# A change to a kernel

A Trainium2 kernel in raw Bass. Each change is traced through the code before it is run; then its result is given, and at the end why.

## The inputs

From the reference program:

~~~python
D_MODEL = 2048
BATCH = 1
SEQ = 256
DEPTH = 1
CHUNK = 64
D_MIX = D_MODEL
NORM_EPS = 1e-6
DSA_WIDTH = D_MIX // 2
DSA_HEAD_DIM = 128
DSA_HEADS = DSA_WIDTH // DSA_HEAD_DIM
IDX_HEADS = 16
IDX_DIM = 64
TOPK_MAX = 256
ROPE_THETA = 10000.0
RWKV_WIDTH = D_MIX - DSA_WIDTH
RWKV_HEAD_DIM = 64
RWKV_HEADS = RWKV_WIDTH // RWKV_HEAD_DIM
DECAY_LORA = 64
AICL_LORA = 64
GATE_LORA = 160
GN_EPS = 64e-5
N_GROUPS = 4
EXPERTS_PER_GROUP = 4
N_EXPERTS = N_GROUPS * EXPERTS_PER_GROUP
TOP_K_IN_GROUP = 2
D_EXPERT = 512
DSA_SPLITS = (DSA_WIDTH, DSA_WIDTH, DSA_WIDTH, IDX_HEADS * IDX_DIM, IDX_DIM, IDX_HEADS)
RWKV_SPLITS = (RWKV_WIDTH, DECAY_LORA, RWKV_WIDTH, RWKV_WIDTH, AICL_LORA, GATE_LORA)
DSA_COLS = sum(DSA_SPLITS)
RWKV_COLS = sum(RWKV_SPLITS)
IN_COLS = DSA_COLS + RWKV_COLS
A_HEADS = 8
A_EXPAND = 128
A_HEAD_V = 128
A_WIDTH = A_HEADS * A_EXPAND
A_CHUNK = 16
B_GROUPS = ((128, 1), (512, 4), (2048, 16))
B_HEADS_PER_GROUP = 4
B_HEAD_DIM = 64
C_WIDTH = 768
def setup_inputs(seed=0):
    out = dict(first_inputs(seed))
    for name, value in second_inputs(seed + 1).items():
        if name != "x":
            out[name + "_2"] = value
    return out
def setup_inputs(seed=0):
    import zlib
    import numpy as np
    out = dict(_drawn_inputs(seed))
    spreads = {}
    factors = {'q_gain': 7.277,
     'k_gain': 8.0,
     'k_k': 22.336,
     'k_a': 3.0,
     'ln_x_w': 6.824,
     'ln_x_b': 26.91,
     'b_route_group': 8.0,
     'b_route_expert': 29.315,
     'rel_bias_2': 49.662,
     'mix_norm_pre_2': 5.194,
     'mix_norm_post_2': 86.251,
     'b_gate_2': 37.926,
     'hgrn_norm_w_2': 53.989,
     'conv_b_2': 64.0,
     'conv_ln_g_2': 200.0,
     'conv_ln_b_2': 200.0,
     'mlp_norm_pre_2': 21.656,
     'mlp_norm_post_2': 88.651,
     'g_ffn': 4.797}
    for name, (base, spread) in spreads.items():
        noise = np.random.default_rng([zlib.crc32(name.encode()), seed]).standard_normal(out[name].shape)
        drawn = base * np.exp(spread * noise) if base else spread * noise
        out[name] = __import__('jax').numpy.asarray(drawn.astype(out[name].dtype))
    for name, factor in factors.items():
        out[name] = (out[name] * factor).astype(out[name].dtype)
    return out
~~~

## The kernel

This version passes the check below. Parts that the changes do not touch are left out, as marked.

~~~python
from contextlib import ExitStack
import numpy as np
import concourse.bass as bass
from concourse import mybir
F32 = mybir.dt.float32
F32R = mybir.dt.float32r
U32 = mybir.dt.uint32
ALU = mybir.AluOpType
ACT = mybir.ActivationFunctionType
AX = mybir.AxisListType
P = 128
D = 2048
S = 256
T = S // P
KT = D // P
# ... lines 16 to 21 stand in the diff
AW = NH * HD
RH, RN = 16, 64
# ... lines 24 to 33 left out
SLICES = 16
GH, GK = 8, 128
# ... lines 36 to 40 left out
CT = CW // P
# ... lines 42 to 65 left out
        block = u // (2 * h) == w // (2 * h)
# ... lines 67 to 109 left out
class Steps:
    def __init__(self, engine, sem):
        self.engine, self.sem, self.n = engine, sem, 0
    def __call__(self, ins):
        self.n += 1
        ins.then_inc(self.sem, 1)
        self.engine.wait_ge(self.sem, self.n)
        return ins
class Ring:
    def __init__(self, nc, sem, buf):
        self.buf = buf
        self.full = [sem(f"slot{i}_full") for i in range(RING)]
        self.free = [sem(f"slot{i}_free") for i in range(RING)]
# ... lines 123 to 126 left out
    def load(self, sp, slot, src, k, cols=NB, view=None):
        sp.wait_ge(self.free[slot], k)
        dst = (self.buf if view is None else view)[:, slot, :, 0:cols]
        sp.dma_start(dst, src).then_inc(self.full[slot], 16)
    def first(self, sp, src, slots=RING, begin=0, view=None):
        for j in range(begin, slots):
# ... lines 133 to 144 stand in the diff
            self.load(sp, j % slots, ap, base[j % slots] + (iters - 1) * per + j // slots + 1, ap.shape[-1])
        for n in range(slots):
            self.loads[n] = base[n] + iters * per
    def done(self, engine, j, i, body, slots=RING):
        engine.wait_ge(self.free[j % slots], i * (body // slots) + (self.uses[j % slots] + j // slots + 2))
    def used(self, iters, body, slots=RING):
        for n in range(slots):
            self.uses[n] += iters * body // slots
class Split:
    HALF = KC // 2
    def __init__(self, stage, ring, act, body, ready=None, slots=RING, width=NB, view=None, align=512):
        self.view = ring.buf if view is None else view
        self.ring, self.act, self.body, self.nc = ring, act, body, stage.chip.nc
        self.ready, self.slots = ready is not None, slots
# ... lines 159 to 165 left out
    def begin_scalar(self, sc, cols=lambda j: NB):
# ... lines 167 to 171 left out
    def begin_vector(self, ve, cols=lambda j: NB):
# ... lines 173 to 179 left out
    def begin_tensor(self, pe):
        pe.sem_inc(self.half_used, 2)
# ... lines 182 to 189 left out
    def chunks(self, make, engine, i, first, last, cols=lambda j: NB):
# ... lines 191 to 196 left out
    def done(self, engine, j, i=0):
        self.ring.done(engine, j, i, self.body, self.slots)
    def half_done(self, engine, j):
        engine.wait_ge(self.half_used, j + 3)
    def hi_half(self, sc, j, half, i, cols=NB):
        ring, slot = self.ring, j % self.slots
# ... lines 203 to 210 left out
    def hi(self, sc, j, i, cols=NB):
        for half in range(2):
            self.hi_half(sc, j, half, i, cols)
    def lo_half(self, ve, j, half, i, cols=NB):
# ... lines 215 to 218 left out
    def lo(self, ve, j, i, cols=NB):
        for half in range(2):
            self.lo_half(ve, j, half, i, cols)
    def use_half(self, pe, j, half, out, parts, k0, first, last, cols=NB, tiles=T, i=0):
# ... lines 223 to 233 left out
    def use(self, pe, j, i, out, parts, k0, first, last, cols=NB, tiles=T):
# ... lines 235 to 255 left out
class Chip:
    def __init__(self, nc, ctx, dram):
# ... lines 258 to 260 left out
        self.ring = Ring(nc, lambda n: ctx.enter_context(nc.semaphore(n)),
                         ctx.enter_context(nc.sbuf_tensor("ring", [P, RING, KC, NB], F32)))
        self.cols = ctx.enter_context(nc.sbuf_tensor("cols", [P, P], F32))
        self.warm = ctx.enter_context(nc.sbuf_tensor("warm", [P, 1], F32))
    def c(self, name):
        at, n = COL[name]
        return self.const[:, at:at + n]
    def warm_root(self):
        self.nc.scalar.activation(self.warm[:], self.c("ones")[:, 0:1], ACT.Sqrt)
class Stage:
    def __init__(self, chip, name):
        self.chip, self.name, self.ctx, self.sems = chip, name, ExitStack(), []
# ... lines 273 to 280 left out
    def sb(self, name, shape, dt=F32, align=32):
        return self.ctx.enter_context(self.chip.nc.sbuf_tensor(f"{self.name}_{name}", shape, dt, align_bytes=align))
    def sem(self, name):
        self.sems.append(self.chip.nc.alloc_semaphore(f"{self.name}_{name}"))
        return self.sems[-1]
    def steps(self, engine, name):
        return Steps(engine, self.sem(name))
CC = {}
# ... lines 289 to 291 left out
    CC[_k] = (_n, _r)
    _n += _r
NPAR = _n
def load_parameters(chip, x, y, sums, zero, first_weights):
    nc, ring, d = chip.nc, chip.ring, chip.dram
    with Stage(chip, "par") as st:
        rows = st.sb("rows", [P, P])
        loaded, rows_in, turned, cleared = (st.sem(n) for n in ("loaded", "rows_in", "turned", "cleared"))
# ... lines 300 to 302 left out
            def _(sp):
                src = d["x"][0].rearrange("(t p) n -> t p n", p=P)
                for t in range(T):
                    sp.dma_start(x[:, t], src[t]).then_inc(x_in[t], 16)
                ring.first(sp, first_weights, 3, 0, ring.packed(W1, FEW))
            @block.tensor
            def _(pe):
                for slot in range(RING):
                    pe.sem_inc(ring.free[slot], 1)
                pe.wait_ge(loaded, 16)
                pe.wait_ge(rows_in, 16 * len(CC))
                nc.tensor.transpose(chip.psum[:, 0, 0:NPAR], rows[0:NPAR, :],
                                    chip.c("ident")[0:NPAR, 0:NPAR]).then_inc(turned, 1)
            @block.vector
            def _(ve):
                nc.vector.memset(zero, 0.0).then_inc(cleared, 1)
                ve.wait_ge(turned, 1)
                nc.vector.tensor_copy(chip.cols[:, 0:NPAR], chip.psum[:, 0, 0:NPAR]).then_inc(cleared, 1)
            @block.scalar
            def _(sc):
                sc.dma_start(chip.const[:], d["consts"][:, 0:MAIN]).then_inc(loaded, 16)
                for name, (at, n) in CC.items():
                    src = d[name]
                    if name == "conv_b_2" or len(src.shape) == 2:
                        src = src.rearrange("a (r p) -> (a r) p", p=P)
                    sc.dma_start(rows[at:at + n, :], src).then_inc(rows_in, 16)
                sc.wait_ge(loaded, 16)
                chip.warm_root()
                for t in range(T):
                    sc.wait_ge(x_in[t], 16)
                    nc.scalar.activation(y[:, t], x[:, t], ACT.Square, accum_out=sums[:, t])
class Normed:
    def __init__(self, chip, st, x, y, sums, out, gain, shift=None):
        self.chip, self.x, self.y, self.sums, self.out, self.gain, self.shift = chip, x, y, sums, out, gain, shift
# ... lines 337 to 345 left out
        nc, step = self.chip.nc, Steps(ve, self.dve)
# ... lines 347 to 362 left out
    def leave_scalar(self, sc, q):
        g = 2 * q
        sc.wait_ge(self.turned, g + 1)
        for k in (2 * g, 2 * g + 1):
            ins = self.chip.nc.scalar.activation(self.out[:, k], self.bank(g)[:, k % 2 * S:(k % 2 + 1) * S], ACT.Identity,
                                                 scale=self.gain[:, k:k + 1],
                                                 bias=0.0 if self.shift is None else self.shift[:, k:k + 1])
# ... lines 370 to 395 left out
class Modulation:
    def __init__(self, chip, ctx):
        nc = chip.nc
        self.chip, self.used, self.loaded, self.left, self.start = chip, 0, 0, 0, 0
        self.row = ctx.enter_context(nc.sbuf_tensor("ada_row", [P, NB], F32))
        self.copied, self.stored = (ctx.enter_context(nc.semaphore(f"ada_{n}")) for n in ("copied", "stored"))
        at = CC["c_2"][0]
        self.c = lambda k: chip.cols[:, at + k:at + k + 1].broadcast_to([P, 32])
        self.bank = lambda part: chip.psum[:, 7]
    def source(self, i, j):
# ... lines 406 to 412 stand in the diff
    def spare_tick(self, j):
        return 9 + 15 * j // 4
    def spare_sync(self, sp):
        for j in range(self.SPARE):
            yield max(0, self.spare_tick(j - 2) + 1)
            if j >= 2:
                sp.wait_ge(self.spent, j - 1)
            sp.dma_start(self.tiles[j % 2], self.source(0, j)).then_inc(self.filled[j % 2], 16)
    def spare_tensor(self, pe):
        nc = self.chip.nc
        for j in range(self.SPARE):
# ... lines 424 to 427 left out
            if k == 0 and part:
                pe.wait_ge(self.copied, part)
            pe.wait_ge(self.filled[j % 2], 16 * (j // 2 + 1))
# ... lines 431 to 433 left out
            mm.then_inc(self.spent, 1)
    def spare_scalar(self, sc):
        for part in range(self.SPARE // KT):
            yield self.spare_tick(part * KT + KT - 1) + 1
            sc.wait_ge(self.spent, part * KT + KT)
            self.row_out(sc)
    def spared(self):
        self.used = self.loaded = self.SPARE
    def begin(self):
        ring = self.chip.ring
        self.loads, self.uses, self.start = list(ring.loads), list(ring.uses), self.loaded
        self.loaded += RING
    def end(self, upto):
        ring, n = self.chip.ring, (upto - self.start) // RING
        ring.loads, ring.uses = [x + n - 1 for x in self.loads], [x + n for x in self.uses]
    def load(self, sp, upto):
        for j in range(self.loaded, upto):
            self.chip.ring.load(sp, j % RING, self.source(0, 0), self.loads[j % RING] + (j - self.start) // RING)
            self.loaded += 1
    def use(self, pe, n):
        ring, nc = self.chip.ring, self.chip.nc
# ... lines 455 to 480 left out
def row(ap):
    return ap.partition_broadcast(P).rearrange("p a n -> p (a n)")
def rwkv(chip, mixT, x1, vt, bonus, ada):
    nc, d, bank = chip.nc, chip.dram, chip.psum
# ... lines 485 to 494 left out
    with Stage(chip, "rw") as st:
        cur = st.sb("cur", [P, T, CUR])
        sig_w, rate = (st.sb(n, [P, T, AW]) for n in ("sig_w", "rate"))
        kk, gate = (x1[:, t].rearrange("p (t n) -> p t n", t=T) for t in range(T))
# ... lines 499 to 542 left out
        with nc.Block() as block:
            @block.sync
            def _(sp):
# ... lines 546 to 556 left out
                sp.dma_start(rows[:, 0], row(d["k_k"])).then_inc(rows_in, 16)
                sp.dma_start(rows[:, 1], row(d["k_a"])).then_inc(rows_in, 16)
# ... lines 559 to 563 left out
                sp.dma_start(rows[:, 2], row(d["r_k"].rearrange("a h c -> a (h c)"))).then_inc(rk_in, 16)
# ... lines 565 to 571 stand in the diff
                nc.gpsimd.memset(low[LW:LW + 1, 0:2], 1.0).then_inc(ones_in, 1)
                po.wait_ge(masks_in, 16)
                eye = over(mask("rw_ident"), 1, SLOT)
                po.wait_ge(ready, 3)
                nc.gpsimd.tensor_copy(NT.rearrange("p (m n) -> p m n", n=H), eye).then_inc(nt_set, 1)
                po.wait_ge(bonus_made, 1)
                nc.gpsimd.tensor_copy(N_.rearrange("p (m n) -> p m n", n=H), eye).then_inc(n_set, 1)
                po.wait_ge(v_in, 48)
                step(nc.gpsimd.tensor_tensor(tall(v_prev), tall(v_prev), tall(v), ALU.subtract))
                step(nc.gpsimd.tensor_tensor(tall(v_prev), tall(v_prev), over(mu_v, 1, T), ALU.mult))
                nc.gpsimd.tensor_tensor(tall(v), tall(v), tall(v_prev), ALU.add).then_inc(v_ready, 1)
            @block.vector
            def _(ve):
# ... lines 585 to 592 left out
                ve.sem_inc(mixed, 1)
                ve.wait_ge(k_in, 48)
                shift(K0, AW)
                ve.wait_ge(rows_in, 32)
# ... lines 597 to 600 left out
                ve.sem_inc(asked, 1)
# ... lines 602 to 737 left out
            def _(pe):
# ... lines 739 to 801 left out
                for f in range(8):
# ... lines 803 to 809 stand in the diff
                        for cp in range(2):
# ... lines 811 to 937 left out
ORDER_OUT = [(0, 0), (0, 1), (1, 0), (1, 1), (0, 2), (0, 3), (1, 2), (1, 3)] + [(b, c) for b in (2, 3) for c in range(KC)]
def mix_output(chip, mixT, x1, vt, bonus, ada, weights, next_weights):
    nc, d, ring, bank = chip.nc, chip.dram, chip.ring, chip.psum
    body, turns_at, spare = len(ORDER_OUT), 3, 8
# ... lines 942 to 944 left out
    sq, gate, v = tall(x1[:, 0]), tall(x1[:, 1]), tall(vt[:])
# ... lines 946 to 952 stand in the diff
        norm, stat, newton = (st.sb(n, [P, T, RH]) for n in ("norm", "stat", "newton"))
        x_in, left, rows_in, dve, centred, squared, asked, rooted, ready, turned, moved = (
            st.sem(n) for n in ("x_in", "left", "rows_in", "dve", "centred", "squared", "asked", "rooted", "ready",
                                "turned", "moved"))
        with nc.Block() as block:
            @block.sync
            def _(sp):
                sp.dma_start(lnr[:, 0], row(d["ln_x_w"])).then_inc(rows_in, 16)
                sp.dma_start(lnr[:, 1], row(d["ln_x_b"])).then_inc(rows_in, 16)
                for j in range(body):
                    b, c = ORDER_OUT[j]
                    if j == spare:
                        sp.wait_ge(turned, 4)
                        sp.dma_start(x1[:], d["x"][0].rearrange("(t p) n -> p t n", p=P)).then_inc(x_in, 16)
                    ring.load(sp, j % FEW, weights(0, b * KC + c), ring.loads[j % FEW] + j // FEW + 1)
                    if j < spare:
                        s = spare_slot(j)
                        ring.load(sp, s, ada.source(0, j), ring.loads[s] + j // FEW + 1)
                for s in range(RING):
                    ring.loads[s] += (body if s < FEW else spare) // FEW
                ada.loaded += spare
                for s in (4, 5, 6, 7, 0, 1, 2, 3):
                    ring.load(sp, s, next_weights(0, s), ring.loads[s] + 1)
                    ring.loads[s] += 1
# ... lines 977 to 1025 left out
            def _(ve):
# ... lines 1027 to 1056 left out
                nc.vector.tensor_tensor(sq, y, gate, ALU.mult).then_inc(ready, 1)
# ... lines 1058 to 1072 left out
SLOTS = AT[3] + CAP[3]
PITCH, ALIGN = 280, 64
class RouteInputs:
# ... lines 1076 to 1080 left out
    def load(self, sp):
        w, b, d = self.w, self.b, self.d
        sp.dma_start(w[:, :, 0:NG], d["w_route_group"][0].rearrange("(k p) n -> p k n", p=P)).then_inc(self.w_in, 16)
        sp.dma_start(w[:, :, NG:], d["w_route_expert"][0].rearrange("(k p) n -> p k n", p=P)).then_inc(self.w_in, 16)
        sp.dma_start(b[:, 0:NG], row(d["b_route_group"])).then_inc(self.b_in, 16)
        sp.dma_start(b[:, NG:], row(d["b_route_expert"])).then_inc(self.b_in, 16)
        sp.dma_start(self.masks[:], d["consts"][:, RT0:NCONST]).then_inc(self.masks_in, 16)
def normed_parts(chip, name, x, y, parts, gain, ada, inputs):
    nc, bank = chip.nc, chip.psum
    with Stage(chip, name) as st:
# ... lines 1091 to 1093 left out
        groups = KT // 2
        src = lambda k: bank[:, k // 2 % 4, k % 2 * S:(k % 2 + 1) * S]
        with nc.Block() as block:
# ... lines 1097 to 1103 stand in the diff
                    nc.scalar.activation(y[:, t], x[:, t], ACT.Square, accum_out=mean[:, t:t + 1]).then_inc(summed, 1)
                root(nc, mean[:], scale[:], asked, rooted)
                for g in range(groups):
                    sc.wait_ge(turned, g + 1)
                    for k in (2 * g, 2 * g + 1):
                        ins = nc.scalar.activation(parts[0][:, k], src(k), ACT.Identity, scale=gain[:, k:k + 1])
                    ins.then_inc(hi_made, 1)
            @block.vector
            def _(ve):
                step = Steps(ve, dve)
                ve.wait_ge(summed, T)
                step(nc.vector.tensor_scalar(mean[:], mean[:], 1.0 / D, 1e-6, ALU.mult, ALU.add))
                inverse_root(nc, step, mean[:], scale[:], tmp[:], asked, rooted)
                for t in range(T):
                    nc.vector.tensor_scalar(y[:, t], x[:, t], scale[:, t:t + 1], None, ALU.mult).then_inc(scaled, 1)
                for g in range(groups):
                    ve.wait_ge(hi_made, g + 1)
                    for k in (2 * g, 2 * g + 1):
                        ins = nc.vector.scalar_tensor_tensor(parts[1][:, k], src(k), gain[:, k:k + 1],
                                                             parts[0][:, k].bitcast(F32), ALU.mult, ALU.subtract)
                    ins.then_inc(lo_made, 1)
            @block.tensor
            def _(pe):
                ada.use(pe, 8)
                pe.wait_ge(scaled, T)
                for g in range(groups):
                    if g >= 4:
                        pe.wait_ge(lo_made, g - 3)
                    for q in range(2 * T):
                        k, t = 2 * g + q // T, q % T
                        mm = nc.tensor.transpose(bank[:, g % 4, q * P:(q + 1) * P], y[:, t, k * P:(k + 1) * P],
                                                 chip.c("ident"))
                    mm.then_inc(turned, 1)
class Routing:
    def __init__(self, ctx, nc):
        sb = lambda n, s, dt=F32, align=32: ctx.enter_context(nc.sbuf_tensor(f"rt_{n}", s, dt, align_bytes=align))
# ... lines 1140 to 1157 left out
def route(chip, y, rt, back, gain, ada, inputs, source):
    nc, d, bank = chip.nc, chip.dram, chip.psum
    N = NG + NE
    with Stage(chip, "route") as st:
# ... lines 1162 to 1173 left out
        slots = st.sb("slots", [P, T, SLOTS], F32R)
# ... lines 1175 to 1177 left out
        (w_hi, w_lo, made, copied, turned, dve, gone, exps, picked, counted, slotted, weighed,
         backs, gathered, hi_made, lo_made) = (
            st.sem(n) for n in ("w_hi", "w_lo", "made", "copied", "turned", "dve", "shifted",
# ... lines 1181 to 1185 left out
        spare = (5, 6, 7, 0)
        gather = lambda k: bank[:, spare[k % 4], 0:SLOTS]
        with nc.Block() as block:
            @block.sync
            def _(sp):
                sp.wait_ge(ordered, 1)
                chip.ring.first(sp, expert_chunk(sp, rt, source))
            @block.tensor
            def _(pe):
# ... lines 1195 to 1200 left out
                pe.wait_ge(copied, 1)
# ... lines 1202 to 1208 left out
                for t in range(T):
                    nc.tensor.matmul(bank[:, 2, 0:NG], chip.c("ones"), pick[:, t], start=(t == 0), stop=(t == T - 1))
                nc.tensor.matmul(bank[:, 2, NG:2 * NG], mask("rt_ahead"), pick[:, 0], start=True, stop=True)
                nc.tensor.matmul(bank[:, 2, 2 * NG:3 * NG], chip.c("ones"), pick[:, 0], start=True, stop=False)
                nc.tensor.matmul(bank[:, 2, 2 * NG:3 * NG], mask("rt_ahead"), pick[:, 1], start=False,
# ... lines 1214 to 1220 stand in the diff
                        pe.wait_ge(lo_made, k - 3)
                    for t in range(T):
                        for n, part in enumerate((y_hi, y_lo)):
                            mm = nc.tensor.matmul(gather(k), part[:, t, k * P:(k + 1) * P], slots[:, t],
# ... lines 1225 to 1245 left out
            def _(sc):
                sc.wait_ge(w_in, 32)
                nc.scalar.copy(w_parts[0][:], w[:]).then_inc(w_hi, 1)
                for t in range(T):
                    nc.scalar.copy(y_hi[:, t], y[:, t]).then_inc(y_cast, 1)
                sc.wait_ge(gone, 1)
                nc.scalar.activation(gp[:], gp[:], ACT.Exp).then_inc(exps, 1)
                sc.wait_ge(gone, 2)
                nc.scalar.activation(ep[:], ep[:], ACT.Exp).then_inc(exps, 1)
                ada.leave(sc)
                for k in range(KT):
                    sc.wait_ge(gathered, k + 1)
                    nc.scalar.activation(rt.slot_parts[0][:, k, 0:SLOTS], gather(k), ACT.Identity,
                                         scale=gain[:, k:k + 1]).then_inc(hi_made, 1)
            @block.vector
            def _(ve):
# ... lines 1262 to 1317 left out
                ve.sem_inc(slotted, 1)
# ... lines 1319 to 1334 left out
                ve.sem_inc(weighed, 1)
# ... lines 1336 to 1349 left out
def experts(chip, x1, rt, back, he, sums, ada, mod, modc, squares, source, next_weights):
    nc, ring, bank, d = chip.nc, chip.ring, chip.psum, chip.dram
    n_up, one = 8, 12
    last = len(ROUNDS) - 1
    body = len(ROUNDS) * one
    base = lambda s: n_up + s * one
    rank = lambda s: ROUNDS[s][0]
    tiles = lambda s: T if rank(s) == 0 else 1
    rows = lambda s: P if rank(s) == 0 else CAP[rank(s)]
    low = lambda s, b: (4 if b % 2 == 0 else 6) if rank(s) == 0 else 4 + b
    ends = lambda s: rank(s) > 0 and ROUNDS[s][1] == EPG - 1
# ... lines 1361 to 1367 stand in the diff
        act_done, he_done, turned, heT_hi, heT_lo, added, placed, returned = (
# ... lines 1369 to 1377 left out
        with nc.Block() as block:
# ... lines 1379 to 1387 stand in the diff
            def _(pe):
                def up(s, j0, ended=None):
                    for j in range(n_up):
                        split.use(pe, j0 + j, 0, lambda t, j=j: bank[0:rows(s), 2 * (j // KC) + t], parts(s),
                                  j % KC * KC, j % KC == 0, j % KC == KC - 1, tiles=tiles(s))
                        if ended is not None and j % 2:
                            give_back(ended, j // 2, 4)
                def down(s, j0, ended=None, behind=None):
                    pe.wait_ge(heT_lo, s + 1)
                    for b in range(4):
# ... lines 1398 to 1403 left out
                        split.use(pe, j0 + b, 0, lambda t, b=b: bank[0:rows(s), low(s, b) + t], he_parts(s), 0, True, True,
                                  tiles=tiles(s))
# ... lines 1406 to 1431 left out
                nc.tensor.transpose(bank[:, 7, 0:n_mod], mod_rows, chip.c("ident")[0:n_mod, 0:n_mod]).then_inc(mod_turned, 1)
# ... lines 1433 to 1477 left out
            def _(ve):
# ... lines 1479 to 1517 left out
                step = Steps(ve, mod_dve)
                ve.wait_ge(mod_in, 32)
                step(nc.vector.tensor_tensor(mod_rows, mod_rows, mod_bias, ALU.add))
# ... lines 1521 to 1527 stand in the diff
                    step(nc.vector.scalar_tensor_tensor(g, g, 1.0, chip.cols[:, c0:c0 + KT], ALU.add, ALU.mult))
# ... lines 1529 to 1545 left out
def feed_forward(chip, act, out, weights, per, x, squares0, gain, shift, part, post):
    nc, ring, bank, d = chip.nc, chip.ring, chip.psum, chip.dram
    flat = act[:].rearrange("p (t k) s -> p t (k s)", t=T)
    gate, bias, at_row = flat[:, 0], flat[:, 1], slice(part * D, (part + 1) * D)
# ... lines 1550 to 1552 left out
    body, last = one * per, SLICES - 1
    rounds, left = divmod(last, per)
    pair = lambda b: 4 if b % 2 == 0 else 6
# ... lines 1556 to 1562 stand in the diff
        r_dve, r_asked, r_rooted, r_summed, n_summed, cleared = (
            st.sem(n) for n in ("r_dve", "r_asked", "r_rooted", "r_summed", "n_summed", "cleared"))
        half_row = lambda h: slice(h * (D // 2), (h + 1) * (D // 2))
# ... lines 1566 to 1569 left out
        weight, squares, warm = st.sb("weight", [P, D]), st.sb("squares", [P, T, D // NB]), st.sb("warm", [P, 1])
        ss, rs, nt = (st.sb(n, [P, T]) for n in ("ss", "rs", "nt"))
        rows_in, dve, squared, asked, rooted, summed, stored = (
            st.sem(n) for n in ("rows_in", "dve", "squared", "asked", "rooted", "summed", "stored"))
        he_parts = lambda k, t: tuple(x[:, k, t * P:(t + 1) * P] for x in heT)
        final = at(rounds, left, 4, 1)
        def steps(engine, step):
            with engine.Fori(0, rounds) as i:
                for e in range(per):
                    step(i, e)
            for e in range(left):
                step(rounds, e)
# ... lines 1582 to 1593 stand in the diff
                        sp.wait_ge(summed, 2 * t + n + 1)
                        sp.dma_start(to[t][:, cols], x[:, t, cols]).then_inc(stored, 16)
                sp.wait_ge(stored, 16 * 2 * T)
            @block.tensor
            def _(pe):
# ... lines 1599 to 1616 left out
                def step(i, e):
                    up(i, base(e))
                    down(i, e, base(e) + n_up)
                    pe.wait_ge(added, at(i, e, 4, 4))
                    turn_he(i, e)
                split.begin_tensor(pe)
                norm.tensor(pe)
# ... lines 1624 to 1630 stand in the diff
                def f(i, e, j):
                    ring.done(sc, j, i, body)
                    sc.wait_ge(he_done, at(i, e, 1, 2))
                    nc.scalar.activation(act_[:], bank[:, 0:2], ACT.Relu).then_inc(act_done, 1)
                def turned_hi(i, e):
                    sc.wait_ge(turned, at(i, e, 1, 1))
# ... lines 1637 to 1639 left out
                def step(i, e):
                    turned_hi(i, e)
                    hi(i, base(e), 2, 6)
                    f(i, e, base(e) + 3)
                    hi(i, base(e), 6, one + 2)
# ... lines 1645 to 1671 left out
            def _(ve):
# ... lines 1673 to 1676 left out
                def turned_lo(i, e):
                    ve.wait_ge(heT_hi, at(i, e, 1, 1))
                    for k in range(2):
                        ks = slice(2 * k, 2 * k + 2)
                        ins = nc.vector.tensor_tensor(heT[1][:, ks], bank[:, 4 + k].rearrange("p (k s) -> p k s", k=2),
                                                      heT[0][:, ks].bitcast(F32), ALU.subtract)
                    ins.then_inc(heT_lo, 1)
                def add(i, e, b, j):
                    ring.done(ve, j, i, body)
                    ve.wait_ge(added, at(i, e, 4, b + 1))
                    cols = slice(b * NB, (b + 1) * NB)
                    nc.vector.tensor_tensor(out[:, :, cols], out[:, :, cols], bank[:, pair(b):pair(b) + 2],
                                            ALU.add).then_inc(added, 1)
                def step(i, e):
                    turned_lo(i, e)
                    lo(i, base(e), 2, n_up + 2)
                    f(i, e)
                    for b in range(4):
                        lo(i, base(e), n_up + 2 + b, n_up + 3 + b)
                        add(i, e, b, base(e) + n_up + b)
                ve.sem_inc(he_done, 1)
# ... lines 1698 to 1715 left out
                ve.wait_ge(cleared, 4)
# ... lines 1717 to 1731 stand in the diff
                        ve.wait_ge(squared, T * b)
                        vstep(nc.vector.tensor_tensor(out[:, :, done], out[:, :, done], over(gate[:, done], 1, T), ALU.mult))
                ve.wait_ge(added, final + 4)
                vstep(nc.vector.tensor_tensor(he[:], out[:, :, rest_], over(gate[:, rest_], 1, T), ALU.mult))
                ve.wait_ge(squared, T * 4)
                vstep(nc.vector.tensor_reduce(ss[:], squares[:], AX.X, ALU.add))
                vstep(nc.vector.tensor_scalar(ss[:], ss[:], 1.0 / D, 1e-6, ALU.mult, ALU.add))
                inverse_root(nc, vstep, ss[:], rs[:], nt[:], asked, rooted)
                for t in range(T):
# ... lines 1741 to 1747 stand in the diff
    mm.then_inc(turned, 1)
BLOCKS = [12, 13, 14, 15] + list(range(12))
GATES = 3 * D // NB
class Ticks:
# ... lines 1752 to 1758 left out
    def rest(self):
        while any(due is not None for _, due in self.parts):
            self()
class Rooms:
    def __init__(self, chip, st):
        self.slots = chip.ring.buf[:, FEW:].rearrange("p s k n -> p (s k n)")
        self.work = None
        self.tab, self.most, self.total = st.sb("tab", [BUCKETS + 1, BH]), st.sb("most", [P, 2, 1]), st.sb("total", [P, 2, 1])
# ... lines 1767 to 1772 left out
class BiasRows:
    def __init__(self, chip, st, rooms):
        self.chip = chip
# ... lines 1776 to 1779 left out
        self.tab_in, self.dve, self.wide, self.made, self.vecs, self.stored = (
            st.sem(n) for n in ("tab_in", "tab_dve", "wide", "bias_made", "vecs", "rows_out"))
    def sync(self, sp):
# ... lines 1783 to 1786 left out
        for h in range(0, BH, 4):
            yield 9 + h
            sp.wait_ge(self.vecs, h + 4)
            sp.dma_start(d["bias_rows"][h:h + 4].rearrange("h p n -> p h n"), self.vec[:, h:h + 4]).then_inc(self.stored, 16)
# ... lines 1791 to 1800 left out
        nc, step = self.chip.nc, Steps(ve, self.dve)
# ... lines 1802 to 1811 left out
class Convolution:
# ... lines 1813 to 1815 left out
        self.chip, self.start, self.stored = chip, start, stored
# ... lines 1817 to 1828 left out
        self.end = start + self.TAPS + 2 * CK
# ... lines 1830 to 1840 left out
        chip, nc, bank = self.chip, self.chip.nc, self.chip.psum
# ... lines 1842 to 1857 left out
                mm = nc.tensor.matmul(bank[:, 7, n * S:n * S + S], chip.c("ones"), (self.acc, self.sq)[n][:, c],
                                      start=(c == 0), stop=(c == CT - 1))
            mm.then_inc(self.summed, 1)
    def scalar(self, sc):
        nc, bank = self.chip.nc, self.chip.psum
# ... lines 1863 to 1873 left out
        for c in range(CT):
            nc.scalar.activation(self.acc[:, c], self.acc[:, c], ACT.Silu, scale=self.col("conv_ln_g_2")[:, c:c + 1],
                                 bias=self.col("conv_ln_b_2")[:, c:c + 1]).then_inc(self.finished, 1)
    def vector(self, ve):
        nc, bank, acc, step = self.chip.nc, self.chip.psum, self.acc, Steps(ve, self.dve)
# ... lines 1879 to 1885 left out
        n, done = step.n, CT // 2
# ... lines 1887 to 1902 left out
        step.n = n
# ... lines 1904 to 1923 left out
        self.chip, self.yT, self.start, self.stored = chip, yT, start, stored
# ... lines 1925 to 1947 left out
        self.after = start + self.FIRST + self.EACH * self.LEVELS
# ... lines 1949 to 1971 left out
        nc, bank = self.chip.nc, self.chip.psum
        for g, (src, _) in enumerate(self.turns):
# ... lines 1974 to 2014 left out
        nc, bank, step = self.chip.nc, self.chip.psum, Steps(sc, self.act)
# ... lines 2016 to 2023 left out
        for g, (_, dst) in enumerate(self.turns):
# ... lines 2025 to 2029 left out
        step(nc.scalar.activation(self.kT, self.z, ACT.Sigmoid, scale=-1.0))
# ... lines 2031 to 2033 left out
        step(nc.scalar.activation(self.qh, self.qh, ACT.Exp, scale=-1.0))
        yield self.start + 13
        sc.wait_ge(self.asked_e, 2)
        step(nc.scalar.activation(self.la, self.la, ACT.Ln, scale=2.0 ** 50))
        step(nc.scalar.activation(self.l1, self.l1, ACT.Ln))
        step(nc.scalar.activation(self.qh, self.qh, ACT.Ln, bias=1.0))
# ... lines 2040 to 2044 left out
        step(nc.scalar.activation(self.suf, self.suf, ACT.Exp, scale=-1.0))
        yield self.start + 19
        step(nc.scalar.activation(self.suf, self.suf, ACT.Ln, bias=1.0))
# ... lines 2048 to 2065 left out
        nc, bank, step = self.chip.nc, self.chip.psum, Steps(ve, self.dve)
# ... lines 2067 to 2161 left out
        self.chip, self.yT, self.start, self.stored = chip, yT, start, stored
# ... lines 2163 to 2168 left out
        self.bias = [tiled(rooms.flat(W, BH * P), P), tiled(rooms.slot(2, 0, BH * S), S)]
        self.probT = tiled(rooms.slot(2, BH * S, n3 * T * P), P)
        self.most, self.total = rooms.most, rooms.total
# ... lines 2172 to 2194 left out
        chip, nc, bank, n3 = self.chip, self.chip.nc, self.chip.psum, len(GROUPS)
# ... lines 2196 to 2198 left out
        for g, (src, _) in enumerate(self.turns):
# ... lines 2200 to 2244 left out
        nc, bank, n3 = self.chip.nc, self.chip.psum, len(GROUPS)
        for g, (_, dst) in enumerate(self.turns):
# ... lines 2247 to 2270 left out
        nc, bank, n3, step = self.chip.nc, self.chip.psum, len(GROUPS), Steps(ve, self.dve)
# ... lines 2272 to 2297 left out
        self.chip, self.yT, self.post = chip, yT, post
# ... lines 2299 to 2301 left out
        self.gate = [[tiled(rooms.slot(0, (3 * n + b) * one, one), NB) for b in range(3)] for n in range(2)]
        self.row, self.bias, self.weight = (rooms.slot(0, at, D) for at in (6 * one, 0, 3 * one))
# ... lines 2304 to 2308 left out
            st.sem(f"mg_{n}") for n in ("used", "taken", "dve", "turned", "m_hi", "m_lo", "row_in", "rows_in", "row_made",
                                        "squared", "left"))
# ... lines 2311 to 2316 left out
    nc, ring, d, bank = chip.nc, chip.ring, chip.dram, chip.psum
    n_in = len(BLOCKS)
    body = (WO0 + ROUNDS2) * KC
    cols = lambda j: W2 if j < n_in * KC else NB
# ... lines 2321 to 2324 left out
        split = Split(st, ring, yT, body, slots=FEW)
# ... lines 2326 to 2947 left out
            def _(pe):
                tick = Ticks(da.tensor(pe), ada.spare_tensor(pe))
                split.begin_tensor(pe)
                norm.tensor(pe)
                for j in range(body):
                    n, c = divmod(j, KC)
                    for half in range(2):
                        if c == half == 0 and n >= 2:
                            pe.wait_ge(evicted, n - 1)
                        if n == 0 and half == 0:
                            pe.wait_ge(split.act_lo, c + 1)
                        split.use_half(pe, j, half, lambda t: bank[:, pair(n).start + t, 0:W1], split.parts, c * KC,
                                       c == half == 0, c == KC - 1 and half == 1, W1)
                        tick()
                tick.rest()
# ... lines 2963 to 2990 left out
            def _(ve):
                tick = Ticks(da.vector(ve))
                norm.factors(ve)
                for q in range(KC):
                    norm.scale(q)
                norm.parts_lo(ve, split, lambda: split.lo(ve, 0, 0, W1), lambda: split.lo(ve, 1, 0, W1))
                for j in range(body):
                    for half in range(2):
                        if j + 2 < body:
                            split.lo_half(ve, j + 2, half, 0, W1)
                        tick()
                tick.rest()
        ring.used(1, body, FEW)
        ada.spared()
def load_order(d):
    win, wout = weight_blocks(d["w_in"][0], W1), weight_blocks(d["w_out"][0], NB)
    gate = d["w_e_gate"][0].rearrange("e (c k p) n -> e c p k n", p=P, k=KC)
# ... lines 3008 to 3040 left out
def program(nc, d):
    src = load_order(d)
    with ExitStack() as ctx:
# ... lines 3044 to 3047 left out
        with Stage(chip, "pro") as st:
            pool, qkT, sums0 = st.sb("pool", [P, 2 * T * D]), st.sb("qkT", [P, 2 * NH * S]), st.sb("sums", [P, T, 1])
            tiles = lambda n: pool[:, n * T * D:(n + 1) * T * D].rearrange("p (t n) -> p t n", t=T)
            load_parameters(chip, tiles(0), tiles(1), sums0, qkT[0:1, 0:RW_COLS], src["win"])
            first_stream(chip, pool, sums0[:], qkT, actT, gain("g_mix"), src["win"], d["proj1"], 1, ada)
        x1 = ctx.enter_context(nc.sbuf_tensor("x1", [P, T, D], F32))
# ... lines 3054 to 3058 left out
        modc = ctx.enter_context(nc.sbuf_tensor("modc", [P, 6 * KT], F32))
        squares = ctx.enter_context(nc.sbuf_tensor("squares", [P, T, D // NB], F32))
        with ExitStack() as moe:
            rt = Routing(moe, nc)
            y = actT[:].rearrange("p (t k) s -> p t (k s)", t=T)
            with Stage(chip, "rin") as rin:
                inputs = RouteInputs(chip, rin)
# ... lines 3066 to 3072 stand in the diff
            part = lambda j: modc[:, j * KT:(j + 1) * KT]
            squares2 = second.enter_context(nc.sbuf_tensor("squares2", [P, T, D // NB], F32))
            second_mixers(chip, x1, actT, part(1), part(0), squares, squares2, src["stream"], src["mlp"])
            h2T = second.enter_context(nc.sbuf_tensor("h2T", [P, KT, S], F32))
# ... lines 3077 to 3085 left out
def declare(nc, arrays):
    d = {n: nc.dram_tensor(f"in_{n}", a.shape, F32, kind="ExternalInput").ap() for n, a in arrays.items()}
    d["out"] = nc.dram_tensor("out_x", (1, S, D), F32, kind="ExternalOutput").ap()
    d["mod"] = nc.dram_tensor("mod", (2, 6 * D), F32, kind="Internal").ap()
# ... lines 3090 to 3110 left out
~~~

## The check

Each version is built for the chip and then run in the instruction-level simulator with its race detector on. The run must end, and the outputs must be finite and agree with the reference within bounds. A version can fail by a data race, a semaphore race, a deadlock, NaN or inf, wrong values, a read of memory that it has not written, or a refusal by the build. The simulator fills memory that was never written with NaN and refuses most reads of bytes that still belong to an earlier tile.

## Change 1, to the kernel above

~~~diff
--- before.py
+++ after.py
@@ -16,6 +16,7 @@
 RING = 8
 FEW = 4
 KC = 4
+KT_HALF = KT // 2
 NB = 512
 HD, NH = 128, 8
 IH, ID = 16, 64
@@ -133,12 +134,13 @@
             ap = src(0, j)
             self.load(sp, j, ap, self.loads[j] + 1, ap.shape[-1], view)
             self.loads[j] += 1
-    def rest(self, sp, src, iters, body, slots=RING):
+    def rest(self, sp, src, iters, body, slots=RING, beside=lambda i, j: None):
         per, base = body // slots, [n - 1 for n in self.loads]
         if iters > 1:
             with sp.Fori(0, iters - 1) as i:
                 for j in range(slots, body + slots):
                     ap = src(i, j) if j < body else src(i + 1, j - body)
+                    beside(i, j - slots)
                     self.load(sp, j % slots, ap, i * per + (base[j % slots] + j // slots + 1), ap.shape[-1])
         for j in range(slots, body):
             ap = src(iters - 1, j)
@@ -406,7 +408,7 @@
         part, k = divmod(self.loaded + j, KT)
         w = self.chip.dram["w_ada_2"][0]
         return w[k * P:(k + 1) * P, part * D:(part + 1) * D].rearrange("p (b n) -> p b n", n=NB)
-    SPARE = 48
+    SPARE = 32
     def spares(self, st, tiles, conditioned):
         self.tiles, self.conditioned = tiles, conditioned
         self.filled, self.spent = [st.sem(f"filled{n}") for n in range(2)], st.sem("spent")
@@ -565,7 +567,7 @@
                 sp.dma_start(masks[:], d["consts"][:, RW0:HG0]).then_inc(masks_in, 16)
                 chip.ring.first(sp, ada.source)
                 ada.begin()
-                ada.load(sp, 72)
+                ada.load(sp, 56)
             @block.gpsimd
             def _(po):
                 step = Steps(po, pool_dve)
@@ -803,7 +805,7 @@
                     t, qh, kind = f // 4, f // 2 % 2, f % 2
                     if f == 3:
                         ada.use(pe, 4)
-                        pe.wait_ge(ada.copied, 4)
+                        pe.wait_ge(ada.copied, 3)
                     if f >= 4:
                         pe.wait_ge(masked, f - 3)
                     for q in range(4 * qh, 4 * qh + 4):
@@ -946,7 +948,7 @@
     pair = lambda b: slice((b % 2) * T, (b % 2) * T + T)
     last = lambda b: max(j for j, at in enumerate(ORDER_OUT) if at[0] == b)
     spare_slot = lambda n: FEW + n % FEW
-    ada.end(72)
+    ada.end(56)
     with Stage(chip, "wout") as st:
         split = Split(st, ring, mixT, body, slots=FEW)
         lnr = st.sb("lnr", [P, 2, AW])
@@ -1097,7 +1099,7 @@
             @block.sync
             def _(sp):
                 inputs.load(sp)
-                ada.load(sp, 96)
+                ada.load(sp, 80)
             @block.scalar
             def _(sc):
                 for t in range(T):
@@ -1214,7 +1216,7 @@
                                  stop=True).then_inc(counted, 1)
                 ada.use(pe, 5)
                 pe.wait_ge(slotted, 1)
-                pe.wait_ge(ada.copied, 6)
+                pe.wait_ge(ada.copied, 5)
                 pe.wait_ge(y_left, T)
                 def gather_in(k):
                     if k >= 4:
@@ -1361,7 +1363,7 @@
     with Stage(chip, "moe") as st:
         split = Split(st, ring, None, body, ready=rt.parts, align=ALIGN)
         heT = [st.sb(f"heT_{n}", [P, KC, S], F32R, ALIGN) for n in ("hi", "lo")]
-        n_mod = 6 * KT
+        n_mod = 5 * KT
         mod_rows, mod_bias = (mod[0:n_mod, n * P:(n + 1) * P] for n in range(2))
         mod_in, mod_dve, mod_turned, mod_made, squared = (
             st.sem(n) for n in ("mod_in", "mod_dve", "mod_turned", "mod_made", "squared"))
@@ -1379,9 +1381,9 @@
             @block.sync
             def _(sp):
                 chunk = expert_chunk(sp, rt, source)
-                sp.wait_ge(ada.stored, 16 * 6)
-                sp.dma_start(mod_rows, d["mod"][0:1].rearrange("a (r p) -> (a r) p", p=P)).then_inc(mod_in, 16)
-                sp.dma_start(mod_bias, d["b_ada_2"].rearrange("a (r p) -> (a r) p", p=P)).then_inc(mod_in, 16)
+                sp.wait_ge(ada.stored, 16 * 5)
+                sp.dma_start(mod_rows, d["mod"][0:1, 0:5 * D].rearrange("a (r p) -> (a r) p", p=P)).then_inc(mod_in, 16)
+                sp.dma_start(mod_bias, d["b_ada_2"][:, 0:5 * D].rearrange("a (r p) -> (a r) p", p=P)).then_inc(mod_in, 16)
                 ring.rest(sp, chunk, 1, body)
                 ring.first(sp, next_weights, FEW)
             @block.tensor
@@ -1521,7 +1523,7 @@
                 lo(0, n_up, n_up + 2)
                 f(0)
                 ve.wait_ge(mod_turned, 1)
-                step(nc.vector.tensor_copy(modc[:], bank[:, 7, 0:n_mod]))
+                step(nc.vector.tensor_copy(modc[:, 0:n_mod], bank[:, 7, 0:n_mod]))
                 ve.sem_inc(mod_made, 1)
                 for part, name in ((1, "mix_norm_pre_2"), (4, "mlp_norm_pre_2")):
                     g, c0 = modc[:, part * KT:(part + 1) * KT], CC[name][0]
@@ -1556,7 +1558,11 @@
     base = lambda e: n_up + e * one
     at = lambda i, e, step, first: i * (per * step) + (e * step + first)
     with Stage(chip, "mlp") as st:
-        split = Split(st, ring, act, body)
+        split = Split(st, ring, act, body, slots=FEW)
+        spare = ring.buf[:, FEW:].rearrange("p s k n -> p s (k n)")
+        tiles, total = (spare[:, 0], spare[:, 1]), spare[:, 2]
+        w_part = d["w_ada_2"][0][:, at_row].rearrange("(k p) n -> k p n", p=P)
+        filled, spent, pool, row_made = [st.sem(f"filled{n}") for n in range(2)], st.sem("spent"), st.sem("pool"), st.sem("row_made")
         n_sums = st.sb("n_sums", [P, T, 2])
         norm = Normed(chip, st, x, out, n_sums[:], act, gain, shift)
         r_ss, r_rs, r_nt = (st.sb(n, [P, T]) for n in ("r_ss", "r_rs", "r_nt"))
@@ -1582,12 +1588,17 @@
         with nc.Block() as block:
             @block.sync
             def _(sp):
-                ring.first(sp, weights, RING, FEW)
+                for n in range(2):
+                    sp.dma_start(tiles[n], w_part[n]).then_inc(filled[n], 16)
+                def beside(i, j):
+                    if j % KT in (5, 13):
+                        e = j % KT // KT_HALF
+                        sp.wait_ge(spent, i * 2 + (e + 1))
+                        sp.dma_start(tiles[e], w_part[bass.ds(i * 2 + (e + 2), 1)].rearrange("k p n -> (k p) n")).then_inc(filled[e], 16)
                 sp.wait_ge(split.act_lo, KT // KC)
-                sp.dma_start(gate, row(d["mod"][0:1, at_row])).then_inc(rows_in, 16)
                 sp.dma_start(bias, row(d["b_ada_2"][:, at_row])).then_inc(rows_in, 16)
                 sp.dma_start(weight[:], row(d[post])).then_inc(rows_in, 16)
-                ring.rest(sp, weights, SLICES // per, body)
+                ring.rest(sp, weights, SLICES // per, body, FEW, beside)
                 to = d["out"][0].rearrange("(t p) n -> t p n", p=P)
                 for t in range(T):
                     for n, cols in enumerate((head, rest_)):
@@ -1624,7 +1635,26 @@
                 up(0, 0)
                 turn_he(0, -1)
                 steps(pe, step)
+                pe.wait_ge(spent, KT)
+                for b in range(4):
+                    mm = nc.tensor.matmul(bank[:, b], chip.c("ones"), total[:, b * NB:(b + 1) * NB], start=True, stop=True)
+                mm.then_inc(row_made, 1)
                 down(rounds, left, base(left))
+            @block.gpsimd
+            def _(po):
+                step = Steps(po, pool)
+                c0 = CC["c_2"][0]
+                for k in range(KT):
+                    c, x = chip.cols[:, c0 + k:c0 + k + 1], tiles[k % 2]
+                    po.wait_ge(filled[k % 2], 16 * (k // 2 + 1))
+                    for b in range(4):
+                        n = slice(b * NB, (b + 1) * NB)
+                        if k == 0:
+                            step(nc.gpsimd.tensor_scalar(total[:, n], x[:, n], c, None, ALU.mult))
+                        else:
+                            step(nc.gpsimd.tensor_scalar(x[:, n], x[:, n], c, None, ALU.mult))
+                            step(nc.gpsimd.tensor_tensor(total[:, n], total[:, n], x[:, n], ALU.add))
+                    po.sem_inc(spent, 1)
             @block.scalar
             def _(sc):
                 hi = lambda i, j0, first, end: split.chunks(split.hi, sc, i, j0 + first, j0 + end)
@@ -1717,15 +1747,17 @@
                 ve.sem_inc(added, 1)
                 f(0, -1)
                 vstep = Steps(ve, dve)
-                ve.wait_ge(rows_in, 48)
-                vstep(nc.vector.tensor_tensor(gate, gate, bias, ALU.add))
-                vstep(nc.vector.tensor_tensor(gate, gate, weight[:], ALU.mult))
                 steps(ve, step)
                 turned_lo(rounds, left)
+                ve.wait_ge(rows_in, 32)
+                ve.wait_ge(row_made, 1)
                 for b in range(4):
                     cols = slice(b * NB, (b + 1) * NB)
                     if b < 2:
                         lo(rounds, base(left), 2 + b, 3 + b)
+                    at_b = slice(b * NB, (b + 1) * NB)
+                    vstep(nc.vector.tensor_tensor(gate[:, at_b], bank[:, b], bias[:, at_b], ALU.add))
+                    vstep(nc.vector.tensor_tensor(gate[:, at_b], gate[:, at_b], weight[:, at_b], ALU.mult))
                     add(rounds, left, b, base(left) + b)
                     if b:
                         done = slice((b - 1) * NB, b * NB)
@@ -1741,7 +1773,7 @@
                     for cols, y in ((head, out[:, t, head]), (rest_, he[:, t])):
                         nc.vector.scalar_tensor_tensor(x[:, t, cols], y, rs[:, t:t + 1], x[:, t, cols], ALU.mult,
                                                        ALU.add).then_inc(summed, 1)
-        ring.used(SLICES // per, body)
+        ring.used(SLICES // per, body, FEW)
 def turn(nc, pe, bank, ident, src, turned):
     for q, x in enumerate(src):
         mm = nc.tensor.transpose(bank[:, q * P:(q + 1) * P], x, ident)
@@ -3066,7 +3098,7 @@
                 normed_parts(chip, "norm_ffn", x1, y, rt.parts, gain("g_ffn"), ada, inputs)
                 he, sums = y[:, 0, 0:T * FE].rearrange("p (t n) -> p t n", t=T), y[:, 1]
                 back = y[:, 0, T * FE:T * FE + (NG - 1) * S].rearrange("p (r s) -> p r s", s=S)
-                ada.end(96)
+                ada.end(80)
                 route(chip, y, rt, back, gain("g_ffn"), ada, inputs, src["moe"])
             experts(chip, x1, rt, back, he, sums, ada, y[:, 0, D - 2 * P:], modc, squares, src["moe"], src["stream"])
         with ExitStack() as second:
~~~

### Trace

1. The diff, in order.
 - `KT_HALF = KT // 2` is 8.
 - `Ring.rest` gains `beside`, called inside the `Fori` body only.
 - `SPARE` goes 48 to 32; `ada.load`/`ada.end` go 72 to 56 and 96 to 80; the `ada.copied` waits go 4 to 3 and 6 to 5.
 - `experts`: `n_mod` becomes 80, `ada.stored` is awaited at 80, the DMAs take `0:5 * D`, and the copy writes `modc[:, 0:n_mod]`.
 - `feed_forward`: the ring drops to FEW slots; slots 4 to 7 hold `tiles` and `total`; new semaphores `filled`, `spent`, `pool`, `row_made`; a gpsimd block; four matmuls into banks 0 to 3; the vector engine reads those banks.

2. Modulation counts. There were 96 chunks, 6 parts of KT = 16. Now there are 80, 5 parts. The spare phase covers 32 (parts 0, 1). The `rwkv` loads run 32 to 56, which is 24, a multiple of RING 8. `ada.end(56)` gives (56-32)/8 = 3, as 72-48 gave before. `mix_output` adds 8: 56 to 64, where 72 to 80 stood. `next_weights` preloads 64 to 72 and `normed_parts` loads 72 to 80, 8 chunks, as 88 to 96 before. `spare_scalar` runs `SPARE // KT` = 2 parts.

3. Copied counts. Does `pe.wait_ge(ada.copied, 3)` match `ada.use(pe, 4)` at f == 3? Every later part index drops by one: chunks used before were 48+n, now 32+n. A wait for 4 after 48+16 = 64 used (4 full parts) becomes 3 after 32+16 = 48 used (3 full parts). The final wait 6 becomes 5. The lines of `use` are left out; the indices move by exactly one part, so the relation holds. `ada.used` starts at SPARE through `spared`.

4. Consumers of part 5. Modc parts 1 and 4 serve gains, parts 0 and 3 shifts, part 2 the mixer's gate, read from `mod` row. Part 5 was read in `feed_forward` as `gate` from `d["mod"]` with `at_row = slice(part * D, (part + 1) * D)`. That DMA is removed and the gate rebuilt from `w_ada_2[:, at_row]`. The call is in left-out lines; part 5 is the one whose modulation vanished. Modc columns 80 to 95 are unwritten; printed readers use parts 0, 1, 4, and the norm of `feed_forward` parts 3, 4. Partitions: `mod_rows` has 80 rows, transposed with `ident[0:80, 0:80]`, giving 80 columns, copied to `modc[:, 0:80]`. Shapes agree.

5. Geometry of spare. `ring.buf` is [128, 8, 4, 512]; `[:, 4:]` rearranged is [128, 4, 2048]. `tiles` are slots 4 and 5, `total` slot 6. `w_part` is [16, 128, 2048], so `w_part[n]` is [128, 2048]. `w_part[bass.ds(...,1)]` is [1, 128, 2048], rearranged to [128, 2048]. The k and p axes step p by 6*D and k by 128*6*D, so they merge.

6. Who else uses slots 4 to 7 at entry? The sync block formerly ran `ring.first(sp, weights, RING, FEW)`, filling 4 to 7 with weights after the previous stage left slots 0 to 3 preloaded. That load waited on `ring.free[slot]`. Now the first DMAs to `tiles` carry no wait. The preceding stage, `second_mixers`, uses slots 4 to 7 through `Rooms` (`chip.ring.buf[:, FEW:]`). Does a Block boundary order them? The former first writers of these slots waited on `ring.free`, whose credit for slots 4 to 7 was not consumed by `Rooms`, and yet `Rooms` data had to be finished; only the end of the earlier `nc.Block()` can have ordered that. A `Stage` also clears its semaphores at exit, in left-out lines. The new DMAs stand after the same boundary.

7. Ring bookkeeping for 4 to 7. After this stage nothing loads the ring (the program ends at the output), so unused counts in `loads` and `uses` of slots 4 to 7 matter to nothing later. `split` with `slots=FEW` is used the same way in `mix_output` and the mixers, body a multiple of 4.

8. Body of `feed_forward`. `one * per` is the body, with one = 12 (8 up, 4 down) as in `experts`; `beside` fires at `j % KT in (5, 13)`. SLICES = 16; `per` is an argument in a left-out call. `ring.rest` runs `Fori(0, 16/per - 1)`. `beside(i, j - slots)` gets j from 0 to body-1. `beside` uses `i * 2 + (e + 1)` for `spent` and index `i * 2 + (e + 2)`, so each iteration should supply 2 tiles. Tiles needed: k = 2..15, 14 of them, so 7 iterations with 2 each: iters = 8, per = 2, body = 24. Then j ranges 0..23: j = 5, 13 and 21, since 21 % 16 = 5.

9. Does j = 21 fire a third time? If body = 24, `21 % KT` = 5, e = 0, and the wait is `spent >= 2i+1` again, loading tile 2i+2 again into `tiles[0]`. That would be a spurious duplicate. If per = 1, body = 12, only j = 5 fires, and iters = 15+1. One must pin `one`. `feed_forward` has `base = lambda e: n_up + e * one` and `at(i, e, 4, ...)`; `base(left) + b` for b below 4 is the down part. The hidden width is D_FF unknown; the scalar and vector lines show `hi(i, base(e), 2, 6)`, `f(i, e, base(e) + 3)`, `hi(i, base(e), 6, one + 2)` and `lo(i, base(e), n_up + 2 + b, ...)`.

10. Fixing n_up. The act is `nc.scalar.activation(act_[:], bank[:, 0:2], ACT.Relu)`, waiting for `ring.done(sc, j)` at `base(e) + 3`, with banks 0:2 holding one T-pair of 512 columns: one up block of KC = 4 chunks of k (each chunk KC*128 = 512 rows of D = 2048). So up is a single product of 4 chunks, unless a second product is gated. In step, `down(i, e, base(e) + n_up)` takes `base(e)` as start of the next up. `f` at base(e)+3 is the end of chunk 3, the fourth. With `hi(…, 2, 6)` before it and `hi(…, 6, one + 2)` after: f comes once chunk 5 is prepared, a two-chunk lead over chunk 3, and nothing else waits on a later up chunk. The loop `for k in range(2)` with bank `4 + k` reads the turned 512-wide he. Relu with one matrix (no gate) gives n_up = 4, one = 8: `lo(i, base(e), 2, n_up + 2)` is 2..6, matching `hi(…, 2, 6)`. So n_up + 2 = 6 settles n_up = 4, and step 8's one = 12 was wrong.

11. Redone: one = 8, body = 8 * per. With 7 iterations of two tiles, per = 2 and body = 16, j in 0..15, firing at 5 and 13 only. `KT` = 16 = body as the modulus suggests. iters = 8, `Fori(0, 7)`. i = 0: j=5 waits `spent >= 1`, loads tile 2 into `tiles[0]`; j=13 waits 2, loads tile 3. i = 3: waits 7 and 8, loads 8 and 9. i = 6: waits 13 and 14, loads 14 and 15. Total 2 + 14 = 16 tiles. The value of `per` itself is in a left-out call; per = 2 is taken from this fit and `rounds, left = divmod(15, 2)` = 7, 1, for which `down(rounds, left, base(left))` and `for e in range(left)` are consistent.

12. Gpsimd waits. k waits `filled[k % 2] >= 16 * (k // 2 + 1)`: k = 0: 16; k = 2: 32; k = 15: 128. Each tile slot has 8 loads, 128 total. One DMA in flight per `filled`, since the next is issued only after `spent` shows k consumed, itself after the previous fill. `spent` is a sem_inc on gpsimd after `step`, whose `wait_ge` on `pool` has already seen the last instruction complete. A sequencer-only increment is unsafe when the prior engine work is merely dispatched; here the completion wait closes that.

13. Could the `spent` wait deadlock the weights? SP blocks at j = 5 until gpsimd finishes tile 0. Gpsimd depends only on `filled` and `chip.cols`. No cycle back to SP's weight loads.

14. Gpsimd operands: tiles, `total` and `cols` are all SBUF; no PSUM. `tensor_scalar` with a [P,1] F32 scalar and `tensor_tensor` are ordinary. Core-to-core hazards: each core works on its own partitions, and `Steps` waits anyway. In-place x on tile is same-pattern. The scalar `c_2` column: `self.c` in `Modulation` reads the same `chip.cols` at `CC["c_2"][0] + k`. Does it hold silu(c) or raw c? `spares(self, st, tiles, conditioned)` takes a `conditioned` semaphore, so the conditioning is applied earlier; both paths read the same columns. Every `Ada` matmul uses `self.c(k)` broadcast over 32, so the values agree whatever they are.

15. Matmul: `chip.c("ones")` is [128,128] F32 used with F32 in `route`, lhsT; rhs `total[:, 512]` F32. The out is `bank[:, b]`, [128, 512], one bank. Ones sums over partitions, replicating into all rows: sum over k, p of c·w. Right. Precision is F32 both ways.

16. Banks 0 to 3 at that point. PE waits `spent >= 16`, then writes banks 0..3, then `down(rounds, left, ...)` uses pairs 4,5 and 6,7 (`pair = 4 if b % 2 == 0 else 6`). Banks 0,1 held the last up product and were read by `f` as Relu into `act_`. Banks 2,3 are likely where he is turned or the alternate; turned_lo reads `bank[:, 4 + k]`, so the turn is in 4, 5. Is the last read of banks 0:2 complete before the matmul? The last step in `steps` on PE ends `up; down; wait added; turn_he(i, e)`; `turn_he` needs he, made from `act_` on vector (`f(i, e)`, and `he_done`), and `act_` from bank 0:2 on scalar. PE's turn_he must wait for `he_done` before transposing `he`, lines left out but he is the transpose source, so its consumers are past reading. Closed: he complete means the Relu from bank and the square are done.

17. Vector reads `bank[:, b]` after `ve.wait_ge(row_made, 1)`, incremented by the fourth matmul; matmuls complete in program order, so all four landed. Meanwhile PE writes only banks 4 to 7. Does vector and scalar concurrently touch banks 0..3? Scalar after `steps` does squares of out in SBUF presumably (lines 1645 to 1671 left out).

18. Ordering on vector: `turned_lo(rounds, left)` increments heT_lo, needed by PE `down`. Vector then waits `row_made`, and PE's row matmuls wait only on `spent` and its own earlier work. Then `down` needs `lo` of chunks. Chunks 0,1 of the final four were made by the loop's `lo(…, n_up+2+b, …)`; b = 0,1 emit 2,3. No cycle: PE's matmuls do not wait for vector beyond turn_he, and SP's last `beside` is in i = 6.
 Is SP's loop able to finish before PE reaches that point? At Fori i = 6, j loads up to body+3 for the next round; j=13 waits spent 14. Gpsimd reaches 14 by itself. The following weights then flow.

19. `gate` storage. `gate, bias = flat[:, 0], flat[:, 1]` share `act`. The bias DMA waits `split.act_lo >= 4`, meaning both parts of act were taken. Gate is first written by vector after `steps`, behind its `rows_in` wait, whose DMAs sync issued after its own wait for `act_lo`, so vector's own lo parts are complete by then; scalar's hi reads are covered by lo needing hi. `gate` is then read as `over(gate[:, done], 1, T)` for done columns (b-1), written in earlier iteration with vstep. The `rest_` columns after b = 3 are all written. Bias and weight: `rows_in >= 32`, two DMAs, all of which must land; matches the lowered 48.

20. Legality on vector: one PSUM input, one SBUF, SBUF output; fine. Steps on `dve` continue counting from 0 with `vstep`, and no waits on `dve` elsewhere are printed. Does the scalar engine wait on a `dve` value for the gate? Scalar lines 1645 to 1671 are left out.

21. Semaphore names: `st.sem("pool")`, `filled0` under stage "mlp" are unique. The count rises by 5 while "mlp" is open. `Fori` expression `i * 2 + (e + 1)` in `wait_ge` is the same form as `done`'s.

22. `ring.free` in the FEW phase. `rest` with slots=4 takes base from loads 0..3, preloaded by `second_mixers` ending with `src["mlp"]`, formerly 4 preloaded and `first(…, RING, FEW)` for the rest. Slot of chunk j is j % 4; preloaded chunks 0..3 are in 0..3. Load j = 4 at i = 0 waits `base + 1 + 1`, matching one use of each slot. Final: `range(slots, body)` for the last iteration.
 Split's two-chunk lead with four slots is used by other stages. `hi` up to `one + 2` reaches 2 chunks ahead, and `lo` likewise; SP can hold 4 ahead.

23. DMA on sync while gpsimd computes: SBUF regions disjoint from weight slots 0..3. The vector shares the port pair, which delays but does not break anything. Sync's dynamic `w_part` address: DRAM with a register offset, the form `weights(i, j)` already needs.

24. Weighing. No printed line leads to a failure. The riskiest new access is the unguarded first DMA into `tiles` in slots 4 and 5; the Block boundary before it closes that, since former loads relied on the same end for `Rooms`. Next is the PE write to banks 0 to 3, closed by turn_he's need of he. Open points are hidden lines: `per`, `turn_he`'s wait and the scalar tail. The forecast is that the version passes.

Verdict before the run: it passes the check (chance of passing: 71 in 100).

### Result

The version deadlocked.

~~~text
DeadlockException: Deadlock detected!
simulate(): machine quiescent with 14 timeline(s) still parked — deadlock:
  The program has branches, so an instruction said to be still to come may never run.
  Core 0: ACT is stuck at I-24697 (RegisterAlu, just before kernel.py:1664): slot7_free (Sem115) is 32 and must be >= 33. Everything found on this core that adds to it has run; PE I-13506 (Matmult, kernel.py:233) is the last in program order.
  Core 0: PE is stuck at I-23586 (EventSemaphor
~~~

## Trying a fix

ACT's line says that `slot7_free` is 32 and must reach 33; PE's own line is cut. In `feed_forward`, scalar `f` calls `ring.done(sc, j, i, body)`, whose default is `slots=RING`. With `n_up` 4 and `one` 8, the first looped `f` has j = 7: slot 7, target `uses` + 7 // 8 + 2, so 33 means 31 earlier uses. The change gave the split and the loads FEW slots, so PE now frees chunk 7 through slot 3, and slot 7 never moves. A repair has to give the waits the same modulus and rate. The vector's `add` has the same slip: j = 8 waits for `uses` + 3 instead of `uses` + 4, too early, and its final j = 12 to 15 name slots 4 to 7. `split.done` carries the split's own slot count, so both calls take it.

~~~diff
--- before.py
+++ after.py
@@ -1660,5 +1660,5 @@
                 hi = lambda i, j0, first, end: split.chunks(split.hi, sc, i, j0 + first, j0 + end)
                 def f(i, e, j):
-                    ring.done(sc, j, i, body)
+                    split.done(sc, j, i)
                     sc.wait_ge(he_done, at(i, e, 1, 2))
                     nc.scalar.activation(act_[:], bank[:, 0:2], ACT.Relu).then_inc(act_done, 1)
@@ -1713,5 +1713,5 @@
                     ins.then_inc(heT_lo, 1)
                 def add(i, e, b, j):
-                    ring.done(ve, j, i, body)
+                    split.done(ve, j, i)
                     ve.wait_ge(added, at(i, e, 4, b + 1))
                     cols = slice(b * NB, (b + 1) * NB)
~~~

Both waits now follow slots 0 to 3 at body // 4 uses per iteration, the count at which PE frees them, so ACT's wait at j = 7 is met by chunk 7 and `add` waits for its own product. No storage or semaphore is added. The risk is what the deadlock hid: another default-slot wait in left-out lines, the row matmuls into banks 0 to 3, or the tail around `gate`. The printed order there looks sound, so a pass is likelier than not. Chance of passing: 80 in 100.

The patched version passed the check.

The pass confirms that no deadlock, race or wrong value was left for the check to find; the patched version was not run on a chip. The patch cures the fault and gives up nothing of the change. The `add` hunk was not run alone, so it is not proven by itself. `n_up` 4, `one` 8 and the closing j = 12 to 15 rest on trace steps 10 and 11, since those definitions are left out. The line in `use_half` by which PE frees a slot is left out too; that it goes by the split's slot count is read from `hi_half`, from the stuck `slot7_free` and from the pass. No other printed `done` call needs mending.

## Why change 1 failed

The rule comes from the code of `done`: a wait for a chunk's release holds for every chunk only if it takes the slot and the count from the same number of slots as the loads and the releases. Before the change all of them used RING, so the default `slots=RING` in `f` and `add` was right, and the calls that went round `Split.done` did no harm.

A chip would hang too: the Trainium skill on debugging hangs lists unsatisfiable semaphore waits as a cause.

The trace in hindsight. Step 10 quoted the faulty wait and passed over it. It wrote it as `ring.done(sc, j)` and used it only to infer `n_up`, without asking which slot count the call took.

Step 7 is incomplete: that the counts of slots 4 to 7 "matter to nothing later" looks past the end of the stage, and did not ask about the stage itself, where `f` waited on one of them. Step 22 checked the loads, the lead and the `rest` thresholds, but not the `done` waits. Step 18's "No cycle" looked at `row_made` and the weight loads, and step 24's "No printed line leads to a failure" falls with these. The counts of tiles, `spent` and `filled` in steps 11 and 12 agree with the printed code, and the patched version keeps those lines and passes.

To carry over. When a change gives a ring user fewer slots, check every wait on that ring's `free` semaphores, including calls that bypass the wrapper and take a default slot count, and recompute both the slot and the threshold.
